# A change to a kernel

A Trainium2 kernel in raw Bass. Each change is traced through the code before it is run; then its result is given, and at the end why.

## The inputs

From the reference program:

~~~python
D_MODEL = 1024
BATCH = 1
SEQ = 256
DEPTH = 2
N_MIXERS = 4
F32 = jnp.float32
ROPE_THETA = 10000.0
DEEPNORM_ALPHA = (2.0 * DEPTH) ** 0.25
DEEPNORM_BETA = (8.0 * DEPTH) ** -0.25
LN_EPS = 1e-5
NEG_INF = -1e30
D_FF = ((8 * D_MODEL + 3 * 256 - 1) // (3 * 256)) * 256
RWKV_HEAD_DIM = 64
RWKV_HEADS = D_MODEL // RWKV_HEAD_DIM
RWKV_LORA_DECAY = 64
RWKV_LORA_ICLR = 64
RWKV_LORA_GATE = 128
RWKV_GN_EPS = 64e-5
GDN_HEAD_DIM = 128
GDN_HEADS = D_MODEL // GDN_HEAD_DIM
GDN_CONV = 4
GDN_CHUNK = 64
GDN_QKV = 3 * GDN_HEADS * GDN_HEAD_DIM
GDN_PROJ = 4 * GDN_HEADS * GDN_HEAD_DIM + 2 * GDN_HEADS
DIFF_HEADS = 8
DIFF_HEAD_DIM = D_MODEL // (2 * DIFF_HEADS)
ATTN_Q_BLOCK = 128
SWA_HEAD_DIM = 64
SWA_Q_HEADS = D_MODEL // SWA_HEAD_DIM
SWA_KV_HEADS = SWA_Q_HEADS // 8
SWA_WINDOW = 128
SWA_QKV = (SWA_Q_HEADS + 2 * SWA_KV_HEADS) * SWA_HEAD_DIM
N_META = 16
BLOCK = 128
SSD_HEADS = 8
SSD_HEAD_DIM = 64
SSD_D = SSD_HEADS * SSD_HEAD_DIM
SSD_GROUPS = 2
SSD_STATE = 64
def setup_inputs(seed=0):
    out = dict(first_inputs(seed))
    for name, value in second_inputs(seed + 1).items():
        if name != "x":
            out[name + "_2"] = value
    return out
def setup_inputs(seed=0):
    import zlib
    import numpy as np
    out = dict(_drawn_inputs(seed))
    spreads = {}
    factors = {'rwkv_w1': 8.0,
     'rwkv_w2': 8.0,
     'rwkv_a0': 5.752,
     'rwkv_k_k': 4.178,
     'rwkv_gn_g': 8.0,
     'rwkv_gn_b': 8.0,
     'gdn_norm_g': 8.0,
     'conv_b_2': 6.205,
     'd_skip_2': 8.0,
     'ssd_norm_g_2': 7.804,
     'fox_f_b_2': 27.984,
     'mla_q_norm_g_2': 8.0,
     'mla_kv_norm_g_2': 8.0}
    for name, (base, spread) in spreads.items():
        noise = np.random.default_rng([zlib.crc32(name.encode()), seed]).standard_normal(out[name].shape)
        drawn = base * np.exp(spread * noise) if base else spread * noise
        out[name] = jnp.asarray(drawn.astype(out[name].dtype))
    for name, factor in factors.items():
        out[name] = (out[name] * factor).astype(out[name].dtype)
    return out
~~~

## The kernel

This version passes the check below. Parts that the changes do not touch are left out, as marked.

~~~python
from contextlib import ExitStack
import numpy as np
import concourse.bass as bass
from concourse import mybir
ALU = mybir.AluOpType
ACT = mybir.ActivationFunctionType
F32 = mybir.dt.float32
F32R = mybir.dt.float32r
AX_X = mybir.AxisListType.X
P = 128
D = 1024
DT = D // P
SEQ = 256
META = 16
TALL = META + SEQ
# ... lines 16 to 22 left out
SLOTS = 10
EPS_LN = 1e-5
NEG = -1e30
DECAY_SCALE = float(np.exp(-0.5))
BANKS = 8
# ... lines 28 to 95 left out
    cols, at = {}, 0
    def add(name, n):
        nonlocal at
        cols[name] = at
        at += n
# ... lines 101 to 126 left out
def constants():
    parts, cols, at = [], {}, 0
    def add(name, a):
        nonlocal at
        a = np.asarray(a, np.float32)
        full = np.zeros((P, a.shape[1]), np.float32)
        full[: a.shape[0]] = a
        cols[name] = at
        at += a.shape[1]
        parts.append(full)
    i = np.arange(P)
# ... lines 138 to 150 stand in the diff
    add("half_mean", np.full((P, P), 2.0 / D))
    add("sign12", np.where(np.arange(12) < 8, 1.0, -1.0)[:, None])
    add("hsel8", np.concatenate([np.repeat(np.arange(8)[None, :] == j, P, 0) for j in range(8)], 1))
    add("reset64", np.broadcast_to((np.arange(SEQ) % 64 != 0)[None, :], (P, SEQ)))
# ... lines 155 to 160 left out
    add("sel12", np.concatenate([np.repeat(np.arange(12)[:, None] == h, P, 1) for h in range(12)], 1))
    freq = (10000.0 ** (-np.arange(0, 32, 2, dtype=np.float32) / 32)).astype(np.float32)
    ang = (freq[i % 16][:, None] * np.arange(TALL, dtype=np.float32)[None, :]).astype(np.float32)
# ... lines 164 to 166 left out
    s64, t64 = r % 64, np.arange(64)[None, :]
    add("before64", s64 < t64)
    add("until64", s64 <= t64)
    add("first64", lv[0].T[s64[:, 0], 0:64])
    for l in range(1, 6):
        add(f"merge64_{l}", lv[l][s64[:, 0], 0:64])
    add("ident64", s64 == t64)
    add("later64", NEG * (s64 > t64))
    cols["_all"] = at
    return cols, np.concatenate(parts, 1)
def stage_tokens(n):
    return SEQ if n < 3 or n == len(STAGES) - 1 else TALL
def after_mixer(l):
    return SEQ if l == DEPTH - 1 else TALL
class Counts:
    def __init__(self):
        self.sent, self.taken, self.last = {}, {}, None
    def sig(self, sem):
        self.sent[sem] = self.sent.get(sem, 0) + 1
        self.last = (sem, self.sent[sem])
        return sem
    def nth(self, sem, n=1):
        self.taken[sem] = self.taken.get(sem, 0) + n
        return self.taken[sem]
def first_and_second_block(nc, stream, ada, params, consts, xin, cin, meta, out):
# ... lines 192 to 195 left out
    CC, _ = constants()
    nv, na, ng = nc.vector, nc.scalar, nc.gpsimd
    with ExitStack() as ctx:
        def sb(name, shape):
            return ctx.enter_context(nc.sbuf_tensor(name, shape, F32))
        def sem(name):
            return ctx.enter_context(nc.semaphore(name))
# ... lines 203 to 213 left out
        arena = over("arena", [P, SLOTS, DT, TALL], F32, arena_at)
# ... lines 215 to 219 left out
        con = sb("con", [P, CC["_n"]])
# ... lines 221 to 228 left out
        XX = sb("XX", [P, 4, 2, P])
        ZZ = sb("ZZ", [P, 4, P])
# ... lines 231 to 233 left out
        cols = sb("cols", [P, 64])
# ... lines 235 to 238 left out
        bank = [ctx.enter_context(nc.psum_tensor(f"bank{b}", [P, 512], F32)) for b in range(BANKS)]
# ... lines 240 to 251 left out
        vstep, astep, pool_step = sem("vector_step"), sem("scalar_step"), sem("pool_step")
        full = {r: [sem(f"bank{b}_full_for_{r}") for b in range(BANKS)] for r in ("vector", "scalar")}
        full_for_vector, full_for_scalar = full["vector"], full["scalar"]
        free = {r: [sem(f"bank{b}_free_by_{r}") for b in range(BANKS)] for r in ("vector", "scalar")}
# ... lines 256 to 265 left out
        v2p, a2p = sem("vector_result_for_tensor"), sem("scalar_result_for_tensor")
        v2a, a2v = sem("vector_result_for_scalar"), sem("scalar_result_for_vector")
# ... lines 268 to 274 left out
        sides_ready, solved_ready = sem("solve_sides_ready"), sem("solved_ready")
        state_ready = sem("chunk_state_ready")
        conds_ready, rows_ready = sem("spread_cond_ready"), sem("piece_rows_ready")
        chunk_added = sem("chunk_added")
# ... lines 279 to 284 stand in the diff
            return acc[:, 0, TALL * half:TALL * half + T]
        def square_sums(T):
            return acc[:, 1, 0:T]
        def slot(i):
            return arena[:, i]
        def tl(i, j, T=SEQ, t0=0):
            return arena[:, i, j, t0:t0 + T]
        def pc(name, j=0, rows=P, width=1):
            return par[0:rows, PC[name] + j:PC[name] + j + width]
        def cm(name, w=P, off=0, rows=P, r0=0):
            return con[r0:rows, CC[name] + off:CC[name] + off + w]
        ident = cm("ident")
        def input_high(stage, k, T):
            return input_parts[stage][:, k, TALL - T:TALL]
        def input_rest(k, T):
            return input_parts["low"][:, k, TALL - T:TALL]
        def hidden_high(f, T):
            return hidden_parts["high"][:, f, 0:T]
        def hidden_rest(f, T):
# ... lines 304 to 313 stand in the diff
        CB = flat(9, 0, 864).rearrange("p (g f) -> p g f", g=2)
        PKT = XX[:, :, :, :].rearrange("p a b f -> p (a b f)")[:, 0:864].rearrange("p (n f) -> p n f", n=2)
        def prob(h):
# ... lines 317 to 323 stand in the diff
        XR = XX.rearrange("p a b f -> p (a b f)").rearrange("p (g e c x f) -> p g e c x f", g=2, e=2, c=2, x=2)
        ZR = ZZ.rearrange("p a f -> p (a f)").rearrange("p (g u f) -> p g u f", g=2, u=4)
        late = con[:, CC["_late"]:CC["_n"]]
        CONDS = silu_t.rearrange("p a t -> p (a t)")[:, 0:32 * DT].rearrange("p (k m) -> p k m", k=DT)
        GRAM_BANKS = ((2, 3), (6, 7))
        spare = ada_ring.rearrange("p a b f -> p (a b f)")
        DTOK = spare[:, 0:3072].rearrange("p (n h c f) -> p n h c f", n=3, h=4, c=2)
        DNEW = spare[:, 3072:4096].rearrange("p (h c f) -> p h c f", h=4, c=2)
        DKEY = spare[:, 4096:5120].rearrange("p (b h c f) -> p b h c f", b=2, h=4, c=2)
        DSTATE = spare[:, 5120:5632].rearrange("p (h f) -> p h f", h=4)
# ... lines 334 to 339 stand in the diff
        SOLVED = (PP.rearrange("p (c e) f -> p c e f", c=2), late[:, 1280:1792].rearrange("p (c e f) -> p c e f", c=2, e=2))
        FACTOR_BANKS = ((4, 5), (2, 3))
        CHUNK_BANKS = ((6, 7), (4, 5))
# ... lines 343 to 346 left out
        def xview(T):
            return TALL - T
# ... lines 349 to 351 left out
        def _(sp):
# ... lines 353 to 364 left out
            for dst, src in ((par[:, :], params), (arena[:, XAS, :, META:TALL], xin), (arena[:, US, :, 0:META], meta)):
# ... lines 366 to 369 left out
            sp.dma_start(con[:, 0:CC["_late"]], consts[:, 0:CC["_late"]]).then_inc(consts_loaded, 16)
            sp.dma_start(masks, consts[:, CC["_n"]:CC["_all"]]).then_inc(masks_loaded, 16)
# ... lines 372 to 380 left out
            sp.dma_start(late, consts[:, CC["_late"]:CC["_n"]]).then_inc(late_loaded, 16)
            for s in range(PROJ_SLABS + RING, slabs):
                slab(s)
            for half in range(2):
                js = slice(4 * half, 4 * half + 4)
                sp.wait_ge(output_ready, 4 * half + 4)
                sp.dma_start(out[:, js], arena[:, US, js, META:TALL]).then_inc(stored, 16)
            sp.wait_ge(stored, 32)
        @block.tensor
        def _(eng):
# ... lines 391 to 393 left out
            def freed(b):
                r = prev[b] or "vector"
                n = pe.nth(free[r][b], 1 if prev[b] else 0)
                prev[b] = None
                return free[r][b], n
            def mm(o, l, r, start=True, stop_=True, hold=False):
                ins = nc.tensor.matmul(o, l, r, start=start, stop=stop_, skip_group_check=True)
                if owed and not hold:
                    ins.then_inc(owed.pop(0), 1)
                return ins
            def transpose_to(o, x, rows=P, hold=False):
                ins = nc.tensor.transpose(o, x, con[0:rows, CC["ident"]:CC["ident"] + rows])
# ... lines 406 to 408 left out
            def closing(b, reader):
                prev[b] = reader
                return full[reader][b]
            def told(b, reader):
                return full[reader][b]
# ... lines 414 to 518 left out
            def norm(T):
# ... lines 520 to 524 left out
                mm(bank[4][:, 0:T], cm("mean"), tl(XAS, 7, T, t0), False, True, hold=True).then_inc(told(4, "vector"), 1)
                eng.wait_ge(squared, pe.nth(squared, 8))
                mm(bank[5][:, 0:T], cm("mean"), tl(9, 7, T), False, True, hold=True).then_inc(told(5, "vector"), 1)
# ... lines 528 to 558 left out
            def row_sums(src_slot, b, reader, sel, width, wait=None):
                eng.wait_ge(*freed(b))
                for j in range(DT):
                    m = mm(bank[b][0:width, 0:SEQ], cm(sel, width, width * j), tl(src_slot, j), j == 0,
                           j == 7, hold=j == 7)
                    if j == 7:
                        m.then_inc(told(b, reader), 1)
            def spread(rows, sel, nrows, banks, close=closing):
                for j in range(DT):
                    b = banks[j // 2]
                    if j % 2 == 0:
                        eng.wait_ge(*freed(b))
                    m = mm(bank[b][:, 256 * (j % 2):256 * (j % 2) + SEQ], cm(sel, P, P * j, nrows), rows,
# ... lines 572 to 597 stand in the diff
                for f in range(DT):
                    m = mm(bank[b][:, f:f + 1], acc[:, n % 2, P * f:P * f + P], one[:, :], True, True, hold=f == 7)
                    if f == 7:
                        m.then_inc(piece_summed, 1)
# ... lines 602 to 616 left out
            def sum_rows(n):
                eng.wait_ge(rows_ready, pe.nth(rows_ready))
                eng.wait_ge(*freed(7))
                for f in range(DT):
                    m = mm(bank[7][:, f:f + 1], acc[:, n % 2, P * (f % 4):P * (f % 4) + P], cm("own_half", 1, f // 4), True,
# ... lines 622 to 627 left out
            U = lambda k: tl(US, k, SEQ, META)
# ... lines 629 to 634 left out
            for k in range(8):
# ... lines 636 to 638 left out
                if k == 7:
                    m.then_inc(told(4, "scalar"), 1)
            owed.append(lerp_used)
            eng.wait_ge(lerp_ready, pe.nth(lerp_ready, 8))
            for k in range(8):
                wk = ring[:, ((at[0] - 8 + k) // BLOCKS) % RING, (at[0] - 8 + k) % BLOCKS, :]
                m = mm(bank[5][64:128, 0:SEQ], wk[:, 64:128], L[0](k), k == 0, k == 7, hold=k == 7)
                if k == 7:
                    m.then_inc(told(5, "scalar"), 1)
            owed.append(lerp_used)
            eng.wait_ge(a2p, pe.nth(a2p, 2))
            for n in range(8):
# ... lines 651 to 653 left out
                mm(bank[b][:, 0:SEQ], wk[0:64, :], small[0:64, 0, 0:SEQ], True, True, hold=True).then_inc(closing(b, "scalar"), 1)
                eng.wait_ge(*freed(b + 1))
                mm(bank[b + 1][:, 0:SEQ], wk[64:128, :], small[64:128, 0, 0:SEQ], True, True, hold=True).then_inc(closing(b + 1, "scalar"), 1)
# ... lines 657 to 662 left out
            eng.wait_ge(a2p, pe.nth(a2p))
# ... lines 664 to 1022 left out
            eng.wait_ge(v2p, pe.nth(v2p))
# ... lines 1024 to 1029 left out
            QT = ((0, 128), (128, 128), (256, 16))
            def by_packed(o, lhs, rhs, hold):
                for i, (s0, sn) in enumerate(QT):
                    m = mm(o[:, s0:T], lhs(i, sn), rhs[0:sn, PK[i]:PK[i] + T - s0], i == 0, i == 2, hold=hold and i == 2)
                return m
            def mixer(l):
# ... lines 1036 to 1046 left out
                eng.wait_ge(a2p, pe.nth(a2p))
                eng.wait_ge(*freed(4))
                eng.wait_ge(*freed(5))
                for k in range(2):
                    m = mm(bank[4][:, 0:T], cm("ones"), tl(6, k, T), k == 0, k == 1, hold=k)
                    if k:
                        m.then_inc(told(4, "vector"), 1)
                mm(bank[5][:, 0:T], cm("ones"), tl(6, 2, T), True, True, hold=True).then_inc(told(5, "vector"), 1)
                project_by_parts("mixer", "kr", l, 1, T, [7], "vector", n0=1)
                left(-(-at[0] // BLOCKS))
                eng.wait_ge(v2p, pe.nth(v2p))
# ... lines 1058 to 1060 left out
                eng.wait_ge(v2p, pe.nth(v2p))
                eng.wait_ge(*freed(6))
                for i, (s0, sn) in enumerate(QT):
                    for n, row in enumerate((4, 5)):
                        o = 24 * i + 12 * n
                        m = transpose_to(bank[6][0:sn, o:o + 12], arena[0:12, 9, row, s0:s0 + sn], rows=12,
                                         hold=i == 2 and n)
                        if i == 2 and n:
                            m.then_inc(told(6, "vector"), 1)
                eng.wait_ge(a2p, pe.nth(a2p))
                eng.wait_ge(v2p, pe.nth(v2p))
                for i, (s0, sn) in enumerate(QT):
                    b = (2, 3, 6)[i]
                    eng.wait_ge(*freed(b))
                    for j in range(4):
                        m = transpose_to(bank[b][0:sn, P * j:P * j + P], tl(2, j, T)[:, s0:s0 + sn], hold=j == 3)
                        if j == 3:
                            m.then_inc(closing(b, "vector"), 1)
                for i, (s0, sn) in enumerate(QT):
                    b = (7, 0, 1)[i]
                    eng.wait_ge(*freed(b))
                    for n, (s, j) in enumerate(((4, 2), (4, 3), (5, 2), (5, 3))):
                        m = transpose_to(bank[b][0:sn, P * n:P * n + P], tl(s, j, T)[:, s0:s0 + sn], hold=n == 3)
                        if n == 3:
                            m.then_inc(closing(b, "scalar"), 1)
                for g in range(2):
                    for i, (s0, sn) in enumerate(QT):
                        b, o = ((4, 0), (5, 0), (5, 144))[i]
                        if i < 2:
                            eng.wait_ge(*freed(b))
                        m = mm(bank[b][0:sn, o:o + T - s0], tl(8, 4 + g, T)[:, s0:s0 + sn],
# ... lines 1092 to 1133 stand in the diff
                        b, o = ((2 * (h % 2), 0), (2 * (h % 2), P), (2 * (h % 2) + 1, 0))[i]
                        dst = bank[b][0:qn, o:o + kn]
                        mm(dst, tl(7, h, T)[:, q0:kn], tl(4 if h < 4 else 5, h % 4 // 2, T)[:, 0:kn], True, False)
                        if h < 4:
                            mm(dst, cm("sel12", qn, P * (8 + h), 12), arena[0:12, 9, 6, 0:kn], False, False)
                        else:
                            mm(dst, tl(8, h - 4, T)[:, q0:kn], tl(4, 7, T)[:, 0:kn], False, False)
                        m = mm(bank[b][0:qn, o + q0:o + kn], con[0:qn, CC["ident"]:CC["ident"] + qn],
# ... lines 1142 to 1150 stand in the diff
                    eng.wait_ge(v2p, pe.nth(v2p))
                    for i, (q0, qn) in enumerate(QT):
                        for kb in range(i + 1):
                            k0, kn = QT[kb]
# ... lines 1155 to 1157 left out
                            if (i, kb) == (2, 2):
                                m.then_inc(told(5, "scalar"), 1)
                    eng.wait_ge(a2p, pe.nth(a2p))
# ... lines 1161 to 1165 left out
                    m = by_packed(bank[b][64 * e:64 * e + 64], lambda i, sn: vt[0:sn, i, 64 * (h % 4):64 * (h % 4) + 64],
                                  PKT[:, h % 2], hold=e)
                    if e:
                        m.then_inc(closing(b, "scalar"), 1)
                for b in (6, 7):
                    eng.wait_ge(*freed(b))
                eng.wait_ge(v2p, pe.nth(v2p))
# ... lines 1173 to 1184 left out
        def _(eng):
            a = Counts()
            act = na.activation
            def norm(T, highs=()):
                act(cols[0:1, 61:62], one[0:1, :], ACT.Sqrt).then_inc(a.sig(astep), 1)
# ... lines 1190 to 1374 left out
            for c in range(4):
                t = slice(64 * c, 64 * c + 64)
                act(rows8(5)[:, t], rows8(4)[:, t], ACT.Exp, scale=-1.0,
                    bias=rows8(4)[:, 64 * c + 63:64 * c + 64]).then_inc(a.sig(a2p if c == 3 else astep), 1)
            eng.wait_ge(ebeta_ready, 1)
            act(ebeta, cols[:, 16:32], ACT.Exp, scale=-1.0).then_inc(a.sig(a2v), 1)
            for p in range(2):
# ... lines 1382 to 1393 left out
                for hb in range(4):
                    b, h = (4, 6, 7, 5)[hb], 4 * p + hb
                    eng.wait_ge(full_for_scalar[b], a.nth(full_for_scalar[b]))
                    for tau in range(2):
                        by = lambda at: at[:, 8 * tau + h:8 * tau + h + 1]
                        act(DTOK[:, 1, hb, tau], bank[b][:, P * tau:P * tau + P], ACT.Copy, scale=by(ebeta)).then_inc(a.sig(astep), 1)
                        act(DTOK[:, 2, hb, tau], bank[b][:, P * tau:P * tau + P], ACT.Copy, scale=by(cols[:, 32:48])).then_inc(a.sig(astep), 1)
                    for tau in range(2):
                        act(DTOK[:, 0, hb, tau], bank[b][:, 256 + P * tau:256 + P * tau + P], ACT.Copy,
                            scale=cols[:, 8 * tau + h:8 * tau + h + 1]).then_inc(a.sig(free["scalar"][b] if tau else astep), 1)
                for cc in (0, 1):
                    eng.wait_ge(full_for_scalar[6 + cc], a.nth(full_for_scalar[6 + cc]))
                    act(DKEY[:, cc], bank[6 + cc][:, :].rearrange("p (h c f) -> p h c f", h=4, c=2), ACT.Copy).then_inc(a.sig(key_ready), 1)
                for c in range(4):
                    eng.wait_ge(full_for_scalar[1], a.nth(full_for_scalar[1]))
                    act(arena[:, 7, 4 * p:4 * p + 4, 64 * c:64 * c + 64], bank[1][:, 0:256].rearrange("p (h f) -> p h f", h=4), ACT.Copy).then_inc(a.sig(free["scalar"][1]), 1)
            eng.wait_ge(*a.last)
            act(slot(8)[:, :, 0:SEQ], slot(7)[:, :, 0:SEQ], ACT.Square).then_inc(a.sig(a2p), 1)
            eng.wait_ge(v2a, a.nth(v2a))
            act(small[0:8, 2, 0:SEQ], small[0:8, 2, 0:SEQ], ACT.Sqrt).then_inc(a.sig(a2v), 1)
# ... lines 1414 to 1416 left out
            act(input_parts["ffn"][:, :, 0:META], arena[:, US, :, 0:META], ACT.Copy).then_inc(a.sig(a2g), 1)
            norm(SEQ, next_highs(3)), norm_out(3, SEQ)
            T = TALL
            QT = ((0, 128), (128, 128), (256, 16))
            def mixer(l):
                weights_high(STAGE_AT[4 + 3 * l] + 2)
                eng.wait_ge(v2a, a.nth(v2a))
                for n in range(6):
                    b = n % 4
                    if n == 3:
                        eng.wait_ge(full_for_scalar[4], a.nth(full_for_scalar[4]))
                        act(rows8(1, T, 12), bank[4][0:12, 0:T], ACT.Identity, bias=cols[0:12, 50:51], scale=cm("sign12", 1, 0, 12)).then_inc(a.sig(astep), 1)
# ... lines 1429 to 1431 left out
                    act(tl(2, n, T), tl(3, 4 + b, T), ACT.Silu, bias=pc(f"conv_b{l}", n)).then_inc(a.sig(free["scalar"][b]), 1)
                    if n % 2 == 0:
                        weights_high(STAGE_AT[4 + 3 * l] + HIGHS + n // 2)
                for n in range(13):
                    b = n % 4
                    eng.wait_ge(full_for_scalar[b], a.nth(full_for_scalar[b]))
                    src = bank[b][:, 0:T]
                    if n < 4:
                        act(tl(3, n, T), src, ACT.Silu).then_inc(a.sig(free["scalar"][b]), 1)
                    elif n < 6:
                        for e in range(2):
                            act(tl(7, 2 * (n - 4) + e, T), src, ACT.Copy, scale=cm("half_fox", 1, e)).then_inc(a.sig(free["scalar"][b] if e else astep), 1)
                    elif n < 10:
                        act(tl(4, n - 6, T), src, ACT.Copy).then_inc(a.sig(free["scalar"][b]), 1)
                    else:
                        act(tl(4, n - 6, T), src, ACT.Copy).then_inc(a.sig(free["scalar"][b]), 1)
# ... lines 1448 to 1450 left out
                act(arena[:, 6, 0:3, 0:T], arena[:, 4, 4:7, 0:T], ACT.Square).then_inc(a.sig(a2p), 1)
                eng.wait_ge(v2a, a.nth(v2a))
                act(small[:, 0:2, 0:T], small[:, 0:2, 0:T], ACT.Sqrt).then_inc(a.sig(a2v), 1)
                for n in range(2):
                    eng.wait_ge(full_for_scalar[n], a.nth(full_for_scalar[n]))
                    for e in range(2):
                        act(tl(7, 4 + 2 * n + e, T), bank[n][:, 0:T], ACT.Copy, scale=cm("half_mla", 1, e)).then_inc(a.sig(free["scalar"][n] if e else astep), 1)
                for n in range(4):
                    b = (0, 1, 4, 5)[n]
                    eng.wait_ge(full_for_scalar[b], a.nth(full_for_scalar[b]))
                    act(tl(5, n, T), bank[b][:, 0:T], ACT.Copy).then_inc(a.sig(free["scalar"][b] if n < 3 else a2p), 1)
                for i, (s0, sn) in enumerate(QT):
                    b = (7, 0, 1)[i]
# ... lines 1464 to 1476 stand in the diff
                act(small[:, 0:2, 0:T], small[:, 0:2, 0:T], ACT.Sqrt).then_inc(a.sig(a2v), 1)
                def turned(h):
                    eng.wait_ge(full_for_scalar[5], a.nth(full_for_scalar[5]))
                    for i, (s0, sn) in enumerate(QT):
                        b, o = ((4, 0), (5, 0), (5, 144))[i]
                        act(PKT[0:sn, h % 2, PK[i]:PK[i] + T - s0], bank[b][0:sn, o:o + T - s0], ACT.Copy).then_inc(a.sig(a2p if i == 2 else astep), 1)
                    if h % 2:
                        b = 6 + h // 2 % 2
                        eng.wait_ge(full_for_scalar[b], a.nth(full_for_scalar[b]))
                        act(tl(US, 4 + h // 2, T), bank[b][:, 0:T], ACT.Copy).then_inc(a.sig(free["scalar"][b]), 1)
                for h in range(8):
                    for i, (q0, qn) in enumerate(QT):
                        b, o = ((2 * (h % 2), 0), (2 * (h % 2), P), (2 * (h % 2) + 1, 0))[i]
                        eng.wait_ge(v2a, a.nth(v2a))
                        act(prob(h)[0:qn, i, 0:q0 + qn], bank[b][0:qn, o:o + q0 + qn], ACT.Exp,
                                 bias=cols[0:qn, 52 + i:53 + i], accum_out=cols[0:qn, 56 + i:57 + i]).then_inc(a.sig(a2v), 1)
# ... lines 1493 to 1506 left out
        def _(eng):
            v = Counts()
            def over_tiles(ap, n, T):
                return ap.unsqueeze(1).to_broadcast([P, n, T])
# ... lines 1511 to 1553 left out
            def norm(n, T, done=None):
# ... lines 1555 to 1557 left out
                def center(q):
                    x = arena[:, XAS, 2 * q:2 * q + 2, t0:t0 + T]
                    nv.tensor_tensor(x, x, over_tiles(bank[4][:, 0:T], 2, T), ALU.subtract).then_inc(v.sig(vstep), 1)
# ... lines 1561 to 1607 left out
            def ffn(n, T):
                q0 = STAGE_AT[n]
                weights_low(q0 + HIGHS)
                for f in range(FT):
                    eng.wait_ge(silu_ready, v.nth(silu_ready))
                    eng.wait_ge(up_full, v.nth(up_full))
                    up = bank[2 * (f % 3) + 1][:, 0:T]
                    nv.tensor_tensor(tl(6 + f // DT, f % DT, T), silu_t[:, f % 2, 0:T], up, ALU.mult).then_inc(v.sig(vstep), 1)
# ... lines 1616 to 1633 stand in the diff
                eng.wait_ge(piece_summed, n + 1)
                nv.tensor_tensor(mods[:, i, at], bank[b][:, 0:DT], pc(f"ada_b{i}", 8 * q, width=DT), ALU.add).then_inc(v.sig(free["vector"][b]), 1)
                eng.wait_ge(*v.last)
                nv.tensor_scalar(mod1[:, i, at], mods[:, i, at], 1.0, None, ALU.add).then_inc(v.sig(vstep), 1)
# ... lines 1638 to 1671 left out
            for j in range(DT):
                nv.tensor_scalar(tl(US, j, SEQ, META), tl(XAS, j, SEQ, META), mod1[:, 0, 8 + j:9 + j],
# ... lines 1674 to 1679 left out
            def lerp(i, s):
                for j in range(DT):
                    nv.scalar_tensor_tensor(out=tl(s, j), in0=tl(9, j), scalar=pc("mu", 8 * i + j),
                                                 in1=tl(US, j, SEQ, META), op0=ALU.mult, op1=ALU.add).then_inc(v.sig(lerp_ready), 1)
# ... lines 1684 to 1687 left out
            nv.tensor_scalar(arena[:, XAS, :, 0:META], arena[:, US, :, 0:META], ALPHA, None, ALU.mult).then_inc(v.sig(base_ready), 1)
# ... lines 1689 to 1700 left out
            eng.wait_ge(a2v, v.nth(a2v))
# ... lines 1702 to 1761 left out
            def merged(g, l):
                eng.wait_ge(full_for_vector[2 + g], v.nth(full_for_vector[2 + g]))
                first = 0 if l < 5 else 1
# ... lines 1765 to 1878 left out
                    nv.tensor_tensor_scan(R(4)[:, cs], cm("ones", 64, 0, 8), R(6)[:, cs], 0.0, ALU.mult, ALU.add).then_inc(v.sig(vstep), 1)
# ... lines 1880 to 1956 left out
            for q in range(4):
                eng.wait_ge(full_for_vector[q], v.nth(full_for_vector[q]))
                nv.tensor_tensor(two(7, q), two(7, q), pair(q), ALU.mult).then_inc(v.sig(free["vector"][q]), 1)
            eng.wait_ge(*v.last)
            nv.scalar_tensor_tensor(out=S(7), in0=S(7), scalar=pc("gdn_norm"), in1=S(6), op0=ALU.mult, op1=ALU.mult).then_inc(v.sig(v2p), 1)
# ... lines 1962 to 1967 left out
            QT = ((0, 128), (128, 128), (256, 16))
            def mixer(l):
                eng.wait_ge(*v.last)
                nv.tensor_tensor(cols[0:12, 50:51], pc(f"dtb{l}", rows=12), cm("sign12", 1, 0, 12), ALU.mult).then_inc(v.sig(v2a), 1)
# ... lines 1972 to 1979 left out
                        nv.tensor_tensor_scan(R(5), cm("ones", 1, 0, 12).to_broadcast([12, T]), R(6), 0.0,
                                                   ALU.mult, ALU.add).then_inc(v.sig(vstep), 1)
# ... lines 1982 to 1984 left out
                nv.tensor_tensor(tl(4, 7, T), bank[6][:, 0:T], cm("cos", T), ALU.mult).then_inc(v.sig(free["vector"][6]), 1)
# ... lines 1986 to 1990 left out
                eng.wait_ge(a2v, v.nth(a2v))
                nv.reciprocal(small[:, 0:2, 0:T], small[:, 0:2, 0:T]).then_inc(v.sig(vstep), 1)
                eng.wait_ge(*v.last)
                for k in range(3):
                    nv.scalar_tensor_tensor(out=tl(4, 4 + k, T), in0=tl(4, 4 + k, T),
                                                 scalar=pc(f"mlaq{l}", k) if k < 2 else pc(f"mlakv{l}"),
                                                 in1=small[:, k // 2, 0:T], op0=ALU.mult, op1=ALU.mult).then_inc(v.sig(v2p if k == 2 else vstep), 1)
                eng.wait_ge(full_for_vector[7], v.nth(full_for_vector[7]))
                nv.tensor_tensor(tl(8, 6, T), bank[7][:, 0:T], cm("sin", T), ALU.mult).then_inc(v.sig(free["vector"][7]), 1)
                eng.wait_ge(*v.last)
                eng.wait_ge(*cosines)
                nv.tensor_tensor(tl(4, 7, T), tl(4, 7, T), tl(8, 6, T), ALU.add).then_inc(v.sig(v2p), 1)
                eng.wait_ge(*v.last)
                eng.wait_ge(full_for_vector[2], v.nth(full_for_vector[2]))
                nv.tensor_tensor(tl(8, 6, T), bank[2][:, 0:T], cm("cos", T), ALU.mult).then_inc(v.sig(free["vector"][2]), 1)
                eng.wait_ge(full_for_vector[3], v.nth(full_for_vector[3]))
                nv.tensor_tensor(tl(8, 7, T), bank[3][:, 0:T], cm("sin", T), ALU.mult).then_inc(v.sig(free["vector"][3]), 1)
                eng.wait_ge(*v.last)
                nv.tensor_tensor(tl(8, 6, T), tl(8, 6, T), tl(8, 7, T), ALU.add).then_inc(v.sig(vstep), 1)
                for g in range(2):
                    nv.tensor_scalar(tl(8, 4 + g, T), tl(2, 4, T), cm("half", 1, g), None, ALU.mult).then_inc(v.sig(vstep), 1)
                eng.wait_ge(*v.last)
                for h in range(4):
                    nv.tensor_scalar(tl(8, h, T), tl(8, 6, T), cm("quarter_mla", 1, h), None, ALU.mult).then_inc(v.sig(vstep), 1)
                eng.wait_ge(full_for_vector[6], v.nth(full_for_vector[6]))
                for i, (s0, sn) in enumerate(QT):
                    nv.tensor_copy(TC[0:sn, i, 0:12], bank[6][0:sn, 24 * i:24 * i + 12]).then_inc(v.sig(vstep), 1)
                    nv.tensor_scalar(TC[0:sn, i, 12:24], bank[6][0:sn, 24 * i + 12:24 * i + 24], -1.0, None, ALU.mult).then_inc(v.sig(v2p if i == 2 else vstep), 1)
                eng.wait_ge(*v.last)
                for i, (s0, sn) in enumerate(QT):
                    b = (2, 3, 6)[i]
                    eng.wait_ge(full_for_vector[b], v.nth(full_for_vector[b]))
                    nv.tensor_tensor(XD[0:sn, i].rearrange("p (h f) -> p h f", h=8),
                                          bank[b][0:sn, :].rearrange("p (h f) -> p h f", h=8),
                                          TC[0:sn, i, 0:8].unsqueeze(2).to_broadcast([sn, 8, 64]), ALU.mult).then_inc(v.sig(free["vector"][b]), 1)
                for g in range(2):
                    for i, (s0, sn) in enumerate(QT):
# ... lines 2028 to 2042 stand in the diff
                    nv.tensor_scalar(small[:, g, 0:T], bank[4 + g][:, 0:T], 1.0 / 256, EPS_LN, ALU.mult, ALU.add).then_inc(v.sig(v2a if g else vstep), 1)
                eng.wait_ge(a2v, v.nth(a2v))
                nv.reciprocal(small[:, 0:2, 0:T], small[:, 0:2, 0:T]).then_inc(v.sig(vstep), 1)
                eng.wait_ge(*v.last)
# ... lines 2047 to 2049 left out
                def finish(h):
                    eng.wait_ge(a2v, v.nth(a2v, 3))
# ... lines 2052 to 2054 left out
                    for i, (q0, qn) in enumerate(QT):
                        x = prob(h)[0:qn, i, 0:q0 + qn]
                        nv.tensor_scalar(x, x, cols[0:qn, 56 + i:57 + i], None, ALU.mult).then_inc(v.sig(v2p if i == 2 else vstep), 1)
                for h in range(8):
                    for i, (q0, qn) in enumerate(QT):
# ... lines 2060 to 2064 left out
                    for i, (q0, qn) in enumerate(QT):
                        nv.tensor_scalar(cols[0:qn, 52 + i:53 + i], cols[0:qn, 40 + i:41 + i], -1.0, None, ALU.mult).then_inc(v.sig(v2a), 1)
                    finish(h)
                nv.memset(cols[:, 60:61], 0.0).then_inc(v.sig(v2p), 1)
            def ssd_out(l, j):
                b = 6 + j % 2
                eng.wait_ge(full_for_vector[b], v.nth(full_for_vector[b]))
                nv.scalar_tensor_tensor(out=tl(US, j, T), in0=tl(2, j, T), scalar=pc(f"dskip{l}", j), in1=bank[b][:, 0:T],
                                             op0=ALU.mult, op1=ALU.add).then_inc(v.sig(free["vector"][b]), 1)
                eng.wait_ge(*v.last)
                nv.tensor_tensor(tl(US, j, T), tl(US, j, T), tl(3, j, T), ALU.mult).then_inc(v.sig(v2a if j == 3 else vstep), 1)
# ... lines 2076 to 2087 left out
        def _(eng):
# ... lines 2089 to 2095 left out
            def base_sums(T):
                t0 = xview(T)
                eng.wait_ge(base_ready, g.nth(base_ready))
                for half, js in ((0, (1, 2, 3)), (1, (5, 6))):
                    s_ = x_sums(half, T)
                    for j in js:
                        if j > 4 * half + 1:
                            eng.wait_ge(*g.last)
                        first = tl(XAS, 4 * half, T, t0) if j == 4 * half + 1 else s_
                        ng.tensor_tensor(s_, first, tl(XAS, j, T, t0), ALU.add).then_inc(g.sig(sums_ready if j == 6 else pool_step), 1)
# ... lines 2106 to 2189 left out
    cols = param_columns()
# ... lines 2191 to 2243 left out
~~~

## The check

Each version is built for the chip and then run in the instruction-level simulator with its race detector on. The run must end, and the outputs must be finite and agree with the reference within bounds. A version can fail by a data race, a semaphore race, a deadlock, NaN or inf, wrong values, a read of memory that it has not written, or a refusal by the build. The simulator fills memory that was never written with NaN and refuses most reads of bytes that still belong to an earlier tile.

## Change 1, to the kernel above

~~~diff
--- before.py
+++ after.py
@@ -138,13 +138,10 @@
     r, c = i[:, None], i[None, :]
     add("ident", r == c)
     add("ones", np.ones((P, P)))
-    add("nstrict", -1.0 * (r < c))
-    add("later_neg", NEG * (r > c))
+    at_or_after = np.arange(TALL)[None, :] >= r
+    add("until_packed", np.concatenate([at_or_after, at_or_after[:, 0:TALL - P], at_or_after[:, 0:META]], 1))
     add("key_neg", NEG * (c > r))
     lv = [(r // 2 ** (l + 1) == c // 2 ** (l + 1)) & (r // 2**l % 2 == 1) & (c // 2**l % 2 == 0) for l in range(7)]
-    add("level0T", lv[0].T)
-    for l in range(1, 7):
-        add(f"level{l}", lv[l])
     add("hsel", np.concatenate([(np.arange(16)[None, :] == 2 * j + r // 64) for j in range(8)], 1))
     add("hselT", np.concatenate([(np.arange(16)[:, None] == 2 * j + c // 64) for j in range(8)], 1))
     add("mean", np.full((P, P), 1.0 / D))
@@ -279,6 +276,7 @@
         decay_ready, grow_ready = sem("chunk_decay_ready"), sem("growth_ready")
         query_ready, ebeta_ready = sem("query_decayed"), sem("beta_growth_ready")
         key_ready = sem("solved_keys_ready")
+        sloped, decayed = sem("exponents_ready"), sem("decayed_grams_ready")
         value_ready, delta_state = sem("new_values_ready"), sem("delta_state_ready")
         XAS, US = 0, 1
         def x_sums(half, T):
@@ -304,10 +302,6 @@
             return hidden_parts["low"][:, f, 0:T]
         PK = (0, TALL, TALL + TALL - P)
         flat = lambda s, a, b: arena[:, s].rearrange("p j t -> p (j t)")[:, a:b]
-        EX = flat(8, 0, 512).rearrange("p (n f) -> p n f", n=2)
-        KB = flat(8, 512, 1024).rearrange("p (n f) -> p n f", n=2)
-        DC = flat(8, 1024, 1536).rearrange("p (n f) -> p n f", n=4)
-        DS = flat(8, 1536, 2048).rearrange("p (n f) -> p n f", n=4)
         XD = flat(6, 0, 1536).rearrange("p (n f) -> p n f", n=3)
         FV = flat(5, 4 * TALL, 4 * TALL + 768).rearrange("p (n f) -> p n f", n=3)
         MV = flat(3, 4 * TALL, 4 * TALL + 768).rearrange("p (n f) -> p n f", n=3)
@@ -317,7 +311,6 @@
             return arena[:, 2, 4:7] if h % 2 else prob_even
         def decay_col(i, h, sn):
             return TC[0:sn, i, 12 + h:13 + h]
-        GM = arena[:, 3].rearrange("p j t -> p (j t)")[:, 0:2048].rearrange("p (u f) -> p u f", u=4)
         def mask64(name, w=64):
             return masks[:, CC[name] - CC["_n"]:CC[name] - CC["_n"] + w]
         GRAM = flat(3, 0, 2048).rearrange("p (g e c s f) -> p g e c s f", g=2, e=2, c=2, s=2)
@@ -334,6 +327,7 @@
         GROW = flat(8, 0, 1024).rearrange("p (h t) -> p h t", h=4)
         DECAY = flat(8, 1024, 1536).rearrange("p (g u f) -> p g u f", g=2, u=4)
         LRAW = flat(8, 1536, 2048).rearrange("p (g u f) -> p g u f", g=2, u=4)
+        EE = spare[:, 0:8 * 432].rearrange("p (h f) -> p h f", h=8)
         ebeta = WL.rearrange("p a b -> p (a b)")[:, 0:16]
         TOKENS = (TOK, late[:, 0:768].rearrange("p (c n f) -> p c n f", c=2, n=3))
         SIDES = (AZ, late[:, 768:1280].rearrange("p (c e f) -> p c e f", c=2, e=2))
@@ -572,26 +566,6 @@
                            True, True, hold=j % 2)
                     if j % 2:
                         m.then_inc(close(b, "vector"), 1)
-            def inverse(levels):
-                for b in range(4):
-                    eng.wait_ge(*freed(b))
-                for l in range(1, levels):
-                    for p in range(2):
-                        eng.wait_ge(v2p, pe.nth(v2p))
-                        for u in (2 * p, 2 * p + 1):
-                            m = mm(bank[p][:, P * (u % 2):P * (u % 2) + P], GM[:, u, 0:P], XX[:, u, 0], True,
-                                   True, hold=u % 2)
-                            if u % 2:
-                                m.then_inc(told(p, "vector"), 1)
-                    for p in range(2):
-                        eng.wait_ge(v2p, pe.nth(v2p))
-                        for u in (2 * p, 2 * p + 1):
-                            o = 2 * P * (u % 2)
-                            if l < levels - 1:
-                                mm(bank[2 + p][:, o:o + P], XX[:, u, 1], ZZ[:, u], True, True)
-                            m = mm(bank[2 + p][:, o + P:o + 2 * P], ZZ[:, u], XX[:, u, 1], True, True, hold=u % 2)
-                            if u % 2:
-                                m.then_inc(told(2 + p, "vector"), 1)
             def sum_piece(n, b, ready):
                 eng.wait_ge(ready, pe.nth(ready))
                 eng.wait_ge(*freed(b))
@@ -1092,42 +1066,26 @@
                                tl(2, 5, T)[:, s0:T], True, True, hold=i != 1)
                         if i != 1:
                             m.then_inc(closing(b, "vector"), 1)
-                def decays(h):
-                    cum = arena[0:12, 9, 5]
+                for h in range(8):
+                    b = h % 4
+                    if h < 4:
+                        eng.wait_ge(*freed(b))
+                    elif h % 2 == 0:
+                        eng.wait_ge(sloped, pe.nth(sloped))
+                    mm(bank[b][:, 0:T], cm("sel12", P, P * h, 12), arena[0:12, 9, 5, 0:T], True, True,
+                       hold=True).then_inc(told(b, "vector"), 1)
+                for j in range(4):
+                    b = 6 + j % 2
+                    eng.wait_ge(*freed(b))
+                    eng.wait_ge(decayed, pe.nth(decayed))
                     for i, (s0, sn) in enumerate(QT):
-                        b, o = ((2 * (h % 2), 0), (2 * (h % 2) + 1, 0), (2 * (h % 2) + 1, 144))[i]
-                        if i < 2:
-                            eng.wait_ge(*freed(b))
-                        mm(bank[b][0:sn, o:o + T - s0], cm("sel12", sn, P * h, 12), cum[:, s0:T], True, False)
-                        m = mm(bank[b][0:sn, o:o + sn], con[0:sn, CC["ident"]:CC["ident"] + sn],
-                               con[0:sn, CC["later_neg"]:CC["later_neg"] + sn], False, True, hold=i != 1)
-                        if i != 1:
-                            m.then_inc(told(b, "scalar"), 1)
-                eng.wait_ge(*freed(0))
-                eng.wait_ge(*freed(1))
-                eng.wait_ge(*freed(2))
-                eng.wait_ge(*freed(3))
-                decays(0)
-                for h in range(8):
-                    if h < 7:
-                        decays(h + 1)
-                    eng.wait_ge(v2p, pe.nth(v2p))
-                    b = 6 + h // 2 % 2
-                    if h % 2 == 0:
-                        eng.wait_ge(*freed(b))
-                    e = h % 2
-                    m = by_packed(bank[b][64 * e:64 * e + 64], lambda i, sn: XD[0:sn, i, 64 * h:64 * h + 64],
-                                  PKT[:, h % 2], hold=e)
-                    if e:
-                        m.then_inc(closing(b, "vector"), 1)
-                eng.wait_ge(a2p, pe.nth(a2p))
-                eng.wait_ge(*freed(4))
-                eng.wait_ge(*freed(5))
-                for g in range(2):
-                    for k in range(2):
-                        m = mm(bank[4 + g][:, 0:T], cm("ones"), tl(2, 2 * g + k, T), k == 0, k == 1, hold=k)
-                        if k:
-                            m.then_inc(told(4 + g, "vector"), 1)
+                        for e in range(2):
+                            h, last = 2 * j + e, i == 2 and e
+                            m = mm(bank[b][64 * e:64 * e + 64, s0:T], XD[0:sn, i, 64 * h:64 * h + 64],
+                                   EE[0:sn, h, PK[i]:PK[i] + T - s0], i == 0, i == 2, hold=last)
+                            if last:
+                                m.then_inc(closing(b, "vector"), 1)
+                eng.wait_ge(sloped, pe.nth(sloped, 2))
                 def logits(h):
                     for i, (q0, qn) in enumerate(QT):
                         kn = q0 + qn
@@ -1142,9 +1100,15 @@
                                con[0:qn, CC["key_neg"]:CC["key_neg"] + qn], False, True, hold=i)
                         if i:
                             m.then_inc(told(b, "vector"), 1)
-                for b in range(4):
-                    eng.wait_ge(*freed(b))
                 logits(0)
+                eng.wait_ge(a2p, pe.nth(a2p))
+                eng.wait_ge(*freed(4))
+                eng.wait_ge(*freed(5))
+                for g in range(2):
+                    for k in range(2):
+                        m = mm(bank[4 + g][:, 0:T], cm("ones"), tl(2, 2 * g + k, T), k == 0, k == 1, hold=k)
+                        if k:
+                            m.then_inc(told(4 + g, "vector"), 1)
                 for h in range(8):
                     if h < 7:
                         logits(h + 1)
@@ -1464,13 +1428,9 @@
                     eng.wait_ge(full_for_scalar[b], a.nth(full_for_scalar[b]))
                     act(FV[0:sn, i], bank[b][0:sn, 0:256], ACT.Copy).then_inc(a.sig(astep), 1)
                     act(MV[0:sn, i], bank[b][0:sn, 256:512], ACT.Copy).then_inc(a.sig(free["scalar"][b]), 1)
-                for h in range(8):
-                    for i, (s0, sn) in enumerate(QT):
-                        b, o = ((2 * (h % 2), 0), (2 * (h % 2) + 1, 0), (2 * (h % 2) + 1, 144))[i]
-                        if i < 2:
-                            eng.wait_ge(full_for_scalar[b], a.nth(full_for_scalar[b]))
-                        act(PKT[0:sn, h % 2, PK[i]:PK[i] + T - s0], bank[b][0:sn, o:o + T - s0], ACT.Exp,
-                                 bias=cols[0:sn, 24 * i + 12 + h - 0:24 * i + 13 + h] if 0 else decay_col(i, h, sn)).then_inc(a.sig(a2v if i == 2 else astep), 1)
+                for j in range(4):
+                    eng.wait_ge(sloped, a.nth(sloped))
+                    act(EE[:, 2 * j:2 * j + 2], EE[:, 2 * j:2 * j + 2], ACT.Exp).then_inc(a.sig(a2v), 1)
                 eng.wait_ge(v2a, a.nth(v2a))
                 act(arena[:, 2, 0:4, 0:T], arena[:, US, 0:4, 0:T], ACT.Square).then_inc(a.sig(a2p), 1)
                 eng.wait_ge(v2a, a.nth(v2a))
@@ -1616,18 +1576,6 @@
                     nv.tensor_tensor(hidden_high(f, T), silu_t[:, f % 2, 0:T], up, ALU.mult).then_inc(v.sig(hidden_ready), 1)
                     if f < FT - 1:
                         weights_low(q0 + HIGHS + 1 + f)
-            def inverse(levels):
-                for l in range(1, levels):
-                    for p in range(2):
-                        eng.wait_ge(full_for_vector[p], v.nth(full_for_vector[p]))
-                        nv.tensor_tensor(ZZ[:, 2 * p:2 * p + 2], bank[p][:, 0:256].rearrange("p (n f) -> p n f", n=2),
-                                              over_tiles(cm(f"level{l}"), 2, P), ALU.mult).then_inc(v.sig(v2p), 1)
-                    for p in range(2):
-                        eng.wait_ge(full_for_vector[2 + p], v.nth(full_for_vector[2 + p]))
-                        first = 0 if l < levels - 1 else 1
-                        x = XX[:, 2 * p:2 * p + 2, first:2]
-                        y = bank[2 + p][:, 0:512].rearrange("p (a b f) -> p a b f", a=2, b=2)[:, :, first:2]
-                        nv.tensor_tensor(x, x, y, ALU.add).then_inc(v.sig(v2p), 1)
             def modulation(n, b):
                 i, q = PIECES[n]
                 at = slice(8 * q, 8 * q + 8)
@@ -2028,15 +1976,31 @@
                         b, o = ((4, 0), (5, 0), (5, 144))[i]
                         if i < 2:
                             eng.wait_ge(full_for_vector[b], v.nth(full_for_vector[b]))
-                        nv.tensor_copy(CB[0:sn, g, PK[i]:PK[i] + T - s0], bank[b][0:sn, o:o + T - s0]).then_inc(v.sig(free["vector"][b] if i != 1 else vstep), 1)
+                        nv.tensor_tensor(CB[0:sn, g, PK[i]:PK[i] + T - s0], bank[b][0:sn, o:o + T - s0],
+                                         cm("until_packed", T - s0, PK[i], sn), ALU.mult).then_inc(v.sig(free["vector"][b] if i != 1 else vstep), 1)
                 eng.wait_ge(*v.last)
-                for h in range(8):
+                def slopes(j):
+                    for h in (2 * j, 2 * j + 1):
+                        b = h % 4
+                        eng.wait_ge(full_for_vector[b], v.nth(full_for_vector[b]))
+                        for i, (s0, sn) in enumerate(QT):
+                            nv.tensor_scalar(EE[0:sn, h, PK[i]:PK[i] + T - s0], bank[b][0:sn, s0:T], decay_col(i, h, sn), 0.0,
+                                             ALU.add, ALU.min).then_inc(v.sig(sloped if h % 2 and i == 2 else vstep), 1)
+                def weighted(j):
                     eng.wait_ge(a2v, v.nth(a2v))
-                    for i, (s0, sn) in enumerate(QT):
-                        x = PKT[0:sn, h % 2, PK[i]:PK[i] + T - s0]
-                        nv.tensor_tensor(x, x, CB[0:sn, h // 4, PK[i]:PK[i] + T - s0], ALU.mult).then_inc(v.sig(v2p if i == 2 else vstep), 1)
-                    if h > 1 and h % 2 == 0:
-                        ssd_out(l, h // 2 - 1)
+                    x = EE[:, 2 * j:2 * j + 2]
+                    nv.tensor_tensor(x, x, CB[:, j // 2].unsqueeze(1).to_broadcast([P, 2, 432]), ALU.mult).then_inc(v.sig(decayed), 1)
+                slopes(0)
+                slopes(1)
+                weighted(0)
+                slopes(2)
+                weighted(1)
+                ssd_out(l, 0)
+                slopes(3)
+                weighted(2)
+                ssd_out(l, 1)
+                weighted(3)
+                ssd_out(l, 2)
                 ssd_out(l, 3)
                 for g in range(2):
                     eng.wait_ge(full_for_vector[4 + g], v.nth(full_for_vector[4 + g]))
~~~

### Trace

1. Hunks in order.
   - Constants: `nstrict`, `later_neg`, `level0T` and `level1..6` go, and `until_packed` comes.
   - Semaphores `sloped` and `decayed` are added.
   - Views `EX`, `KB`, `DC`, `DS` and `GM` go. `EE` comes, on `spare[:, 0:3456]`.
   - TensorE: `inverse` goes. `decays` becomes eight broadcast matmuls in banks 0-3, with SSD products in banks 6/7. `logits(0)` moves ahead of the `ones` sums in banks 4/5.
   - ScalarE: 24 Exps become 4 over `EE` pairs.
   - VectorE: `inverse` goes, `CB` is masked, and `slopes` and `weighted` are added.

2. Constants. The widths are 272 + 144 + 16 = 432, matching `PK = (0, 272, 416)`. Block i masks with `cm("until_packed", T - s0, PK[i], sn)`, so block 1 takes columns 272:416, where entry c is `c >= r`, meaning t-128 >= s-128. Block 2 takes 416:432. The removed columns are 128 + 128 + 128 + 6·128 = 1152 against 432 added, so `con` shrinks by 720. Would a scratch view in `late` shrink too, since `late[:, 1280:1792]` needs 1792 columns? The `_late` assignment is not printed. The removed names precede `hsel`, and `sel12` alone is 1536 columns. No printed line shows a shortfall. `lv` stays defined for `first64` and `merge64`.

3. Arithmetic. The matmul with `sel12` at `P * h` places cum[h, t] on all 128 partitions. `decay_col` is `TC[..., 12 + h]`, written by `bank[6] * -1.0`, hence -cum[s]. `ALU.add, ALU.min` with 0.0 gives min(cum_t - cum_s, 0). The decay sum falls with t, so kept entries are unchanged. Entries with t < s become exp(0) and are zeroed by the mask in `CB`. No huge exponent arises in valid rows. Pair j uses `CB[:, j // 2]`, which equals h // 4 for h = 2j and 2j+1.

4. TensorE, banks 0-3. Before h = 0..3, `freed(b)` meets the scalar closings of 0 and 1 (`FV`/`MV` copies) and the vector closings of 2 and 3 (`XD`). For h = 4 the wait is `sloped` >= 1, sent by `slopes(0)` at h = 1, i = 2, after the reads of banks 0 and 1. h = 5 uses bank 1, covered by the same value. h = 6 waits for 2, which frees 2 and 3. VectorE is strict FIFO by the Trainium skill's TensorE page, so the last of the six instructions stands for the earlier ones. No bank is rewritten while read.

5. TensorE, banks 6/7. j = 0 takes bank 6, closed last by `XD`; j = 1 takes 7, closed by ScalarE. j = 2 needs `ssd_out(l, 0)`, and j = 3 needs `ssd_out(l, 1)`. Do the two interleaved groups per bank clear each other's bits? e = 0 writes partitions 0-63 and e = 1 writes 64-127, which are different quadrants. The skill's PSUM page says groups in different quadrants are independent. Each first block covers 0:272, and later blocks add to 128:272 and 256:272. The single increment sits on i = 2, e = 1, and matmuls complete in program order.

6. Deadlock. Vector order is slopes 0, slopes 1, weighted 0, slopes 2, weighted 1, `ssd_out` 0, slopes 3, weighted 2, `ssd_out` 1, weighted 3, `ssd_out` 2, 3.
   - `weighted(0)` needs ScalarE's first Exp, which needs `sloped` 1.
   - `slopes(2)` needs h = 4, 5, released by `sloped` 1.
   - `ssd_out` 0 needs j = 0, which follows h = 6, 7 (`sloped` 2, already sent) and `decayed` 1.
   - j = 2 needs `decayed` 3 from `weighted(2)` and the release of bank 6. Both precede `ssd_out` 2.
   - The final TensorE wait takes `sloped` to 4.

   The order closes without a cycle.

7. Counts. `sloped` is sent 4 times and taken 1+1+2 = 4 on TensorE and 4 on ScalarE per mixer. `decayed` is 4 against 4. `a2v` drops from 8 to 4 on both sides. Eight `v2p` vanish from sender and waiter alike. The second mixer starts level. None of these is cleared here.

8. Moved `logits(0)`. The four `freed(b)` waits go with it. After `sloped` 4 every reader of banks 0-3 has finished, and their `prev` is None. Its inputs `tl(7, 0)` and `tl(4, 0)` come from ScalarE before the earlier `a2p` from `tl(5, 3)`, and row 6 from VectorE; its writer is left out, and the earlier `v2p` waits remain. The `ones` sums still wait for `a2p` and `freed(4)`, `freed(5)`. VectorE consumes them before logits, and nothing makes TensorE wait for that in between. That closes.

9. `EE` storage. TensorE's reads in mixer 0 finish before bank 6/7 closes, which `ssd_out` awaits, so the next mixer's `slopes` are ordered. In the first mixer the region held `DTOK` and part of `DNEW`, whose work lies before the stage's norm. Whether another left-out line uses `spare` in the mixer cannot be seen.

10. Full-height accesses. `slopes` writes only 16 partitions of columns 416:432, yet `act(EE[:, 2 * j:2 * j + 2], ...)` reads all 128. Are rows 16-127 unwritten? Columns 0:3072 were written over every partition by the `DTOK` activations. The h = 7 tail, 3440:3456, falls in `DNEW`, whose writer is not printed; the same bytes also belong to the loaded `ada_ring`. Likewise `CB[:, ...]` reads rows 16-127 of slot 9, flat 416:432 and 848:864, which is j = 1 at 144:160 and j = 3 at 32:48. The norm's `tl(9, j)` work before the mixer covers 0:272 of each tile. So the bytes hold old data, not unwritten memory, as far as shown.

11. Could that leftover reach a result? TensorE reads `EE[0:sn, h, ...]`, so rows 16-127 of the tail are never contracted. A second mixer exponentiates whatever those rows then hold and might overflow to inf there. `weighted` then reads and rewrites those rows at full height too, and only TensorE's reads leave them out. This is the one place where a non-finite value could turn up on the way, and its size cannot be formed from the printed lines.

12. Operand rules. `weighted` has both SBUF inputs starting at partition 0, with a middle broadcast. The masked `CB` has one PSUM and one SBUF input. `slopes` has one PSUM tensor and a `[sn, 1]` SBUF scalar. The matmul widths of 272 fit one bank. All are legal.

13. Weighing. Algebra, counts, banks and order hold. The riskiest new access is the 128-partition Exp over the 16-row tail. The contraction on `EE[0:sn, ...]` keeps it out of the results. The forecast is a pass, with residual risk in inf or NaN in those dead rows or in unseen users of `spare`.

Verdict before the run: it passes the check (chance of passing: 77 in 100).

### Result

The version read memory that it had not written, or went out of bounds.

~~~text
RuntimeError: Attempt to read data for sbuf tensor ada_ring_52 (id: 10) accessed memory that's potentially conflicting with
  - high_51 (line 206, 
~~~

## Trying a fix

The message, cut after `high_51 (line 206,`, says that a read through `ada_ring` met bytes belonging to `high`. `EE` is a view of `spare`, hence of `ada_ring`. `slopes` writes columns 0:416 of each head on 128 partitions, but 416:432 only on `sn` = 16. The added Exp over `EE[:, 2 * j:2 * j + 2]` reads all 128, so rows 16-127 of the tail still belong to `high`, likely filled by left-out weight code after `DTOK`. Step 10 took those bytes for old readable data. The reads must end where the writes end. `weighted` repeats the slip on `EE`, and it reads `CB` at full height too, whose block 2 also fills 16 rows. Splitting both at `PK[2]` adds no access; a memset would add writes.

~~~diff
--- before.py
+++ after.py
@@ -1431,5 +1431,7 @@
                 for j in range(4):
                     eng.wait_ge(sloped, a.nth(sloped))
-                    act(EE[:, 2 * j:2 * j + 2], EE[:, 2 * j:2 * j + 2], ACT.Exp).then_inc(a.sig(a2v), 1)
+                    for rows, c0, c1 in ((P, 0, PK[2]), (META, PK[2], 432)):
+                        x = EE[0:rows, 2 * j:2 * j + 2, c0:c1]
+                        act(x, x, ACT.Exp).then_inc(a.sig(a2v if c0 else astep), 1)
                 eng.wait_ge(v2a, a.nth(v2a))
                 act(arena[:, 2, 0:4, 0:T], arena[:, US, 0:4, 0:T], ACT.Square).then_inc(a.sig(a2p), 1)
@@ -1989,6 +1991,8 @@
                 def weighted(j):
                     eng.wait_ge(a2v, v.nth(a2v))
-                    x = EE[:, 2 * j:2 * j + 2]
-                    nv.tensor_tensor(x, x, CB[:, j // 2].unsqueeze(1).to_broadcast([P, 2, 432]), ALU.mult).then_inc(v.sig(decayed), 1)
+                    for rows, c0, c1 in ((P, 0, PK[2]), (META, PK[2], 432)):
+                        x = EE[0:rows, 2 * j:2 * j + 2, c0:c1]
+                        nv.tensor_tensor(x, x, CB[0:rows, j // 2, c0:c1].unsqueeze(1).to_broadcast([rows, 2, c1 - c0]),
+                                         ALU.mult).then_inc(v.sig(decayed if c0 else vstep), 1)
                 slopes(0)
                 slopes(1)
~~~

Every `EE` and `CB` element now read was written in the same mixer: 128 rows of 0:416 and 16 rows of 416:432. `a2v` and `decayed` still rise once per pair, on the second instruction, so the counts stay level. The remaining risk is the overlap itself: if `high` holds weights prefetched for a later stage while `EE` is live, a matmul will read overwritten bytes. No printed line settles that, so a second fault may follow. Chance of passing: 72 in 100.

The patched version passed the check.

The run confirms that ending the reads where the writes end clears the refusal; the patched version was not run on a chip. The patch cures the fault and adds no wait, but each pair now takes two Exps and two multiplies, so 8 Exps per mixer against the change's 4. The `CB` half was not tested alone. That left-out weight code filled the tail stays a guess. The overwritten weights that the forecast feared did not show.

## Why change 1 failed

The deciding rule is the check's own: it refuses most reads of bytes that still belong to another buffer, whatever becomes of the value read. Before the change each Exp read a bank and wrote `PKT[0:sn, ...]`, and each multiply read only that extent, so these two operations read no such byte. The results never depended on the tail: TensorE contracts only `EE[0:sn, h, ...]`. On a chip (not run) the values read from the tail would reach no result through `EE`. The Exp and the multiply also wrote the tail in place, over bytes that the message gives to `high`; whether those bytes were still needed cannot be seen in the printed lines.

The trace in hindsight. Step 10 found the place, asked "Are rows 16-127 unwritten?", and closed it wrongly. It held that columns 0:3072 were "written over every partition by the `DTOK` activations", and concluded "old data, not unwritten memory". An earlier write through `spare` was taken as lasting ownership.

The printed code gave reason for doubt. `DTOK` belongs to an earlier stage, the mixer itself calls `weights_high`, and `over("arena", ...)` suggests that buffers are laid over others. For the h = 7 tail, 3440:3456, the step had no printed writer, only "the loaded `ada_ring`", yet went on.

Step 9 left open whether a line not shown uses `spare` in the mixer, but did not ask who wrote the bytes last, or through which buffer. Step 13 picked out the right access, but named inf, NaN and unseen users of `spare` as its risk and not a refusal of the read itself. Step 11 is right that the dead rows are never contracted, but that protects the result, not the read. No run reported its inf, and the patched version no longer exponentiates or multiplies those rows.

To carry over. When per-block operations that wrote only `[0:sn]` are merged into one full-height operation on reused scratch, list the rows and columns the short last block leaves unwritten, and find who last wrote them and through which buffer. That dead rows never reach a result does not satisfy this checker.
